# A change to a kernel

A Trainium2 kernel in Tile. Each change is traced through the code before it is run; then its result is given, and at the end why.

## The inputs

From the reference program:

~~~python
D_MODEL = 1024
BATCH = 1
SEQ = 256
DEPTH = 2
N_MIXERS = 2
N_ATTN_LAYERS = (DEPTH + 1) // 2
N_SSM_LAYERS = DEPTH // 2
HEAD_DIM = 64
N_HEADS = D_MODEL // (2 * HEAD_DIM)
Q_BLOCK = 128
REL_BUCKETS = 32
REL_MAX_DIST = 128
GROUP_CH = 16
GROUPS = D_MODEL // GROUP_CH
SSM_STATE = 64
SSM_CHUNK = 128
D_FF = 2816
FFN_RESIDUAL = 0.5
PLE_DIM = 256
N_NORMS = 8
RMS_EPS = 1e-6
NEG_INF = -1e30
DEPTH_2 = 1
N_Q_HEADS = 8
N_KV_HEADS = 2
WINDOW = 128
ATT_BLOCK = 128
N_BUCKETS = 32
MAX_DISTANCE = 128
REC_HEADS = 4
REC_KEY_DIM = 128
REC_VAL_DIM = 128
REC_CHUNK = 64
EPS = 1e-6
ATT_Q_W = N_Q_HEADS * HEAD_DIM
ATT_KV_W = N_KV_HEADS * HEAD_DIM
REC_K_W = REC_HEADS * REC_KEY_DIM
REC_V_W = REC_HEADS * REC_VAL_DIM
IN_W = ATT_Q_W + 2 * ATT_KV_W + 2 * REC_K_W + 2 * REC_V_W + 2 * D_MODEL
_drawn_inputs = setup_inputs
def setup_inputs(seed=0):
    out = dict(first_inputs(seed))
    for name, value in second_inputs(seed + 1).items():
        if name != "x":
            out[name + "_2"] = value
    return out
def setup_inputs(seed=0):
    import zlib
    import numpy as np
    out = dict(_drawn_inputs(seed))
    spreads = {}
    factors = {'ssm_lam_re': 64.0,
     'ssm_b_re': 2.856,
     'ssm_b_im': 2.865,
     'ssm_c_re': 2.846,
     'ssm_c_im': 2.875,
     'ssm_b_glu': 8.0,
     'rel_bias_2': 3.139,
     'norm_ffn1_2': 6.564,
     'norm_mix_2': 4.636,
     'attn_sinks_2': 64.0,
     'rec_norm_2': 34.198,
     'norm_ffn2_2': 6.859,
     'norm_ple_2': 64.0,
     'w_ple_gate_2': 2.921}
    for name, (base, spread) in spreads.items():
        noise = np.random.default_rng([zlib.crc32(name.encode()), seed]).standard_normal(out[name].shape)
        drawn = base * np.exp(spread * noise) if base else spread * noise
        out[name] = __import__('jax').numpy.asarray(drawn.astype(out[name].dtype))
    for name, factor in factors.items():
        out[name] = (out[name] * factor).astype(out[name].dtype)
    return out
~~~

## The kernel

This version passes the check below. Parts that the changes do not touch are left out, as marked.

~~~python
import math
from contextlib import ExitStack
import concourse.bass as bass
import concourse.tile as tile
from concourse import mybir
from concourse.masks import make_identity
F32 = mybir.dt.float32
F32R = mybir.dt.float32r
AF = mybir.ActivationFunctionType
ALU = mybir.AluOpType
PSUM = bass.MemoryType.PSUM
S = 256
D = 1024
FF = 2816
KD = D // 128
KF = FF // 128
RAW = 2
RING = 4
EPS = 1e-6
class Stream:
    def __init__(self, k):
        self.k = k
        self.src = []
        self.raw = {}
        self.hi = {}
        self.lo = {}
        self.loaded = 0
        self.split = 0
        self.used = 0
        self.pieces = self.hi_pieces = 1
        self.behind = []
        self.held = False
    def add(self, ap):
        self.src.append(ap)
        return len(self.src) - 1
    def cols(self, w, c0, n):
        v = w.rearrange("(k p) c -> p k c", p=128)
        nk = v.shape[1]
        per = 2048 // n
        ids = [self.add(v[:, k0:k0 + per, c0:c0 + n]) for k0 in range(0, nk, per)]
        return Block(self, ids, per, n)
    def rows(self, w, k0, nk):
        v = w.rearrange("(k p) c -> p k c", p=128)
        ids = [self.add(v[:, k:k + 2, :]) for k in range(k0, k0 + nk, 2)]
        return Block(self, ids, 2, v.shape[2])
    def load(self):
        i = self.loaded
        t = self.k.p_raw.tile([128, 2048], F32, tag="raw", name=f"raw{i}")
        s = self.src[i]
        n = 2 if i == 0 else s.shape[1]
        for a in range(0, s.shape[1], n):
            self.k.nc.sync.dma_start(out=t.rearrange("p (a b) -> p a b", b=s.shape[2])[:, a:a + n], in_=s[:, a:a + n])
        self.raw[i] = t
        self.loaded += 1
    def cut(self, hp=1):
        with ExitStack() as c:
            for i in self.behind:
                c.enter_context(self.k.tc.issue_after(i))
            self.cut_now(hp)
    def cut_now(self, hp=1):
        nc, i = self.k.nc, self.split
        hi = self.k.p_hl.tile([128, 2048], F32R, tag="whi", name=f"whi{i}")
        lo = self.k.p_hl.tile([128, 2048], F32R, tag="wlo", name=f"wlo{i}")
        raw = self.raw.pop(i)
        def parts(n):
            return [slice(o, o + 2048 // n) for o in range(0, 2048, 2048 // n)]
        for c in parts(max(hp, self.hi_pieces)):
            nc.scalar.activation(out=hi[:, c], in_=raw[:, c], func=AF.Copy)
        for c in parts(max(hp, self.pieces)):
            nc.vector.tensor_tensor(out=lo[:, c], in0=raw[:, c], in1=hi.bitcast(F32)[:, c], op=ALU.subtract)
        self.hi[i], self.lo[i] = hi, lo
        self.split += 1
    def pump(self, limit=None):
        if self.held:
            return
        n = len(self.src)
        while True:
            moved = False
            if self.loaded < n and self.loaded < self.split + RAW:
                self.load()
                moved = True
            if (self.split < self.loaded and self.split < self.used + RING
                    and (limit is None or self.split < limit)):
                self.cut()
                moved = True
            if not moved:
                return
    def done(self, i):
        assert i == self.used, (i, self.used)
        del self.hi[i], self.lo[i]
        self.used += 1
class Block:
    def __init__(self, st, ids, per, n):
        self.st, self.ids, self.per, self.n = st, ids, per, n
    def get(self, kt):
        i = self.ids[kt // self.per]
        assert i in self.st.hi, (i, self.st.split, self.st.used)
        o = (kt % self.per) * self.n
        return self.st.hi[i][:, o:o + self.n], self.st.lo[i][:, o:o + self.n]
    def done(self):
        for i in self.ids:
            self.st.done(i)
class K:
    def __init__(self, ctx, tc, ins, out):
# ... lines 105 to 107 left out
        self.p_raw = e(tc.tile_pool(name="rawp", bufs=RAW))
        self.p_hl = e(tc.tile_pool(name="hlp", bufs=RING))
        self.p_w = e(tc.tile_pool(name="w", bufs=2))
        self.p_acc = e(tc.tile_pool(name="acc", bufs=2, space=PSUM))
        self.p_mm = e(tc.tile_pool(name="mm", bufs=4, space=PSUM))
        self.p_d = e(tc.tile_pool(name="scratch", bufs=1, space=bass.MemoryType.DRAM))
        self.st = Stream(self)
# ... lines 115 to 143 left out
    def bias_rows(self):
        nc = self.nc
        tb, oh = self.tb, self.oh
        p = self.psum("tab")
# ... lines 148 to 161 left out
    def slot(self, tag, shape, dt=F32):
        return self.p_c.tile(shape, dt, tag=f"slot{tag}", name=f"slot{tag}")
    def psum(self, name="mm"):
        return self.p_mm.tile([128, 512], F32, tag="mm", name=name)
    def inv_root(self, out, ms):
        nc = self.nc
        nc.gpsimd.tensor_scalar(out=ms, in0=ms, scalar1=EPS, scalar2=None, op0=ALU.add)
        self.last_pow = nc.gpsimd.tensor_tensor(out=out, in0=ms, in1=self.nhalf[:, 0:ms.shape[1]], op=ALU.pow)
# ... lines 170 to 177 left out
    def add_normed(self, t, m, g, by, scale, acc=None):
# ... lines 179 to 189 left out
        nc.vector.scalar_tensor_tensor(out=self.x[t], in0=y, scalar=r, in1=self.x[t], op0=ALU.mult, op1=ALU.add)
# ... lines 191 to 195 left out
    def to_T(self, src, n, hi, lo):
        nc = self.nc
        for a in range(0, n, 4):
            m = min(4, n - a)
            p = self.psum("tp")
            for b in range(m):
                nc.tensor.transpose(p[:, b * 128:(b + 1) * 128], src[:, (a + b) * 128:(a + b + 1) * 128], self.ident)
            self.split3(p[:, 0:m * 128].rearrange("p (a b) -> p a b", b=128), hi[:, a:a + m, :], lo[:, a:a + m, :])
    def split3(self, src, hi, lo):
        nc = self.nc
        self.last_hi = nc.scalar.activation(out=hi, in_=src, func=AF.Copy)
        nc.vector.tensor_tensor(out=lo, in0=src, in1=hi.bitcast(F32), op=ALU.subtract)
# ... lines 208 to 214 left out
    def xs(self, out, blk, kts, t, x, start, stop, c0=0, n=None):
        mm = self.nc.tensor.matmul
        n = n or blk.n
        tk = slice(t * 128, t * 128 + 128)
        for j, (kw, kx) in enumerate(kts):
# ... lines 220 to 222 left out
            parts = [(slice(o, min(o + 512, n)), slice(c0 + o, c0 + min(o + 512, n))) for o in range(0, n, 512)]
# ... lines 224 to 234 left out
    def ws(self, out, blk, c0, kts, x):
        mm = self.nc.tensor.matmul
        for j, kt in enumerate(kts):
# ... lines 238 to 240 left out
            mm(out, wh[:, c0:c0 + 128], xh, start=first, stop=False)
            mm(out, wh[:, c0:c0 + 128], xl, start=False, stop=False)
            mm(out, wl[:, c0:c0 + 128], xh, start=False, stop=last)
class Stage:
# ... lines 245 to 262 left out
    def trans(self, t):
        k = self.k
        tk = slice(t * 128, t * 128 + 128)
# ... lines 266 to 278 left out
class FFN(Stage):
# ... lines 280 to 283 left out
    def plan(self):
        st = self.k.st
        self.blk = []
        for c in range(0, FF, 512):
            n = min(512, FF - c)
            self.blk.append((c, n, st.cols(self.w_in, c, n), st.cols(self.w_in, FF + c, n)))
        self.wo = [st.rows(self.w_out, kt, 2) for kt in range(0, KF, 2)]
    def start(self, t, mid=lambda: None):
        k, nc = self.k, self.k.nc
        if t == 0:
            self.gt = [k.slot(c, [128, n, S], F32R) for c, n in zip("ABCDEFG", (8, 8, 6, 6, 6, 6, 4))]
        c, n, bg, bu = self.blk[0]
        kts = [(i, i) for i in range(KD)]
        pg = k.psum("pg")
        k.st.pump()
        k.xs(pg, bg, kts, t, k.xT, True, True)
        t1 = self.gate(pg)
        if t == 1:
            bg.done()
        pu = k.psum("pu")
        k.xs_mid(pu, bu, t, mid)
        if t == 1:
            bu.done()
        full = k.p_w.tile([128, 512], F32, tag="full", name="full")
        nc.vector.tensor_tensor(out=full, in0=t1, in1=pu, op=ALU.mult)
        if t == 0:
            self.full0 = full
        else:
            for tt, f in ((0, self.full0), (1, full)):
                tk = slice(tt * 128, tt * 128 + 128)
                self.later.append(lambda f=f, tk=tk: k.to_T(f, 4, *[g[:, :, tk] for g in self.g_at(0, 4)]))
        k.st.pump()
    def first(self):
        k, nc = self.k, self.k.nc
        self.trans(0)
        with k.tc.issue_after(k.last_norm.ins):
            k.st.cut(4)
        self.gt = [k.slot(c, [128, n, S], F32R) for c, n in zip("ABCDEFG", (8, 8, 6, 6, 6, 6, 4))]
        c, n, bg, bu = self.blk[0]
        ps = []
        for b in (bg, bu):
            p = [k.psum("pf") for t in range(2)]
            for h in (0, 4):
                if b is not bg or h:
                    k.st.load()
                    k.st.cut(2)
                for t in range(2):
                    if t and not h and b is bg:
                        with k.tc.issue_after(k.last_hi.ins):
                            self.pre(1)
                        self.trans(1)
                    k.xs(p[t], b, [(i, i) for i in range(h, h + 4)], t, k.xT, h == 0, h == 4)
            b.done()
            ps.append(p)
            if b is bg:
                t1 = [self.gate(q) for q in p]
        k.st.pump()
        for t in range(2):
            f = k.p_w.tile([128, 512], F32, tag="full", name="full")
            k.last_mul = nc.vector.tensor_tensor(out=f, in0=t1[t], in1=ps[1][t], op=ALU.mult)
            tk = slice(t * 128, t * 128 + 128)
            self.later.append(lambda f=f, tk=tk: k.to_T(f, 4, *[g[:, :, tk] for g in self.g_at(0, 4)]))
        k.st.pump()
    def g_at(self, kt, n):
        a, b = kt // 8, kt // 6
        return self.gt[a][:, kt - 8 * a:kt - 8 * a + n, :], self.gt[3 + b][:, kt - 6 * b:kt - 6 * b + n, :]
    def gT(self, kt):
        h, l = self.g_at(kt, 1)
        return h[:, 0, :], l[:, 0, :]
    def gate(self, pg, w=512):
        k, nc = self.k, self.k.nc
        t1 = k.p_w.tile([128, 512], F32, tag="t1", name="t1", bufs=2)
        k.last_gate = nc.scalar.activation(out=t1[:, 0:w], in_=pg[:, 0:w], func=AF.Silu)
        return t1
    def pre(self, t):
# ... lines 359 to 361 left out
    def rest(self):
        k, nc = self.k, self.k.nc
        left = sum(2 * (n // 256) for _, n, _, _ in self.blk[1:]) + len(self.wo) - self.END
        for c, n, bg, bu in self.blk[1:]:
            k.st.pump()
            t1s = []
            for m in range(0, n, 256):
                p = k.psum("pg")
                for q in range(2):
                    k.ws(p[:, q * 256:(q + 1) * 256], bg, m + q * 128, range(KD), k.xT)
                t1s.append(self.gate(p))
# ... lines 373 to 376 left out
            bg.done()
            k.st.pump()
            for m in range(0, n, 256):
                p = k.psum("pu")
# ... lines 381 to 388 left out
            bu.done()
            k.st.pump()
        self.acc = [k.p_acc.tile([128, D], F32, tag="acc", name=f"acc{t}") for t in range(2)]
        nw = len(self.wo)
        for j in range(nw - self.END):
            k.st.pump()
            for t in range(2):
                k.xs(self.acc[t], self.wo[j], [(0, 2 * j), (1, 2 * j + 1)], t, self.gT, j == 0, False)
            self.wo[j].done()
            k.bg_step(left)
            left -= 1
        k.st.pump()
    def end(self, t, mid):
        k = self.k
        nw = len(self.wo)
        for j in range(nw - self.END, nw):
# ... lines 405 to 409 left out
            if t == 1:
                self.wo[j].done()
                k.st.pump()
    def epi(self, t):
        k, nc = self.k, self.k.nc
        a = self.acc[t]
        if self.g_post is None:
            nc.vector.scalar_tensor_tensor(out=k.x[t], in0=a, scalar=0.5, in1=k.x[t], op0=ALU.mult, op1=ALU.add)
# ... lines 418 to 421 left out
class PLE(Stage):
    PARTS = (slice(0, 512), slice(512, 768), slice(768, 1024))
# ... lines 424 to 427 left out
        st = self.k.st
# ... lines 429 to 434 left out
    def loads(self):
# ... lines 436 to 440 left out
        for t in range(2):
            tk = slice(t * 128, t * 128 + 128)
            k.to_T(self.pt[:, t, :], 2, self.ph[:, :, tk], self.pl[:, :, tk])
        self.pj = k.slot("A", [128, 2, D])
    def filler(self):
        k, nc = self.k, self.k.nc
        for t in range(2):
            for o in range(0, D, 512):
                p = k.psum("pj")
                k.xs(p, self.wp, [(0, 0), (1, 1)], t, lambda kt: (self.ph[:, kt, :], self.pl[:, kt, :]), True, True, c0=o, n=512)
                nc.scalar.activation(out=self.pj[:, t, o:o + 512], in_=p, func=AF.Copy)
        self.wp.done()
        k.st.pump()
    def mid(self):
        self.trans(1)
    def start(self, t, mid=lambda: None):
# ... lines 457 to 459 left out
        k.st.pump()
    def end(self, t, mid):
        k = self.k
        if t == 1 and self.g_post is None:
            self.acc.append([k.psum("pz")[:, 0:c.stop - c.start] for c in self.PARTS])
# ... lines 465 to 469 left out
        for j, b in enumerate(self.wg):
# ... lines 471 to 473 left out
            if t == 1:
                b.done()
                k.st.pump()
    def epi(self, t):
        k, nc = self.k, self.k.nc
        a = self.acc[t]
        if self.g_post is None:
            th = k.p_w.tile([128, D], F32, tag="sq", name="thg", bufs=1)
            for n, c in enumerate(self.PARTS):
                nc.scalar.activation(out=th[:, c], in_=a[n] if t else a[:, c], func=AF.Tanh, scale=0.5)
                nc.vector.scalar_tensor_tensor(out=th[:, c], in0=th[:, c], scalar=1.0, in1=self.pj[:, t, c], op0=ALU.add, op1=ALU.mult)
                nc.vector.scalar_tensor_tensor(out=k.x[t][:, c], in0=th[:, c], scalar=0.5, in1=k.x[t][:, c], op0=ALU.mult, op1=ALU.add)
# ... lines 486 to 489 left out
        nc.vector.scalar_tensor_tensor(out=m, in0=th, scalar=1.0, in1=self.pj[:, t], op0=ALU.add, op1=ALU.mult)
# ... lines 491 to 493 left out
class Diff(Stage):
# ... lines 495 to 498 left out
    def plan(self):
        st = self.k.st
        self.bv = [st.cols(self.w_qkv, 2048 + 512 * j, 512) for j in range(2)]
        self.bqk = []
        for j in range(2):
            self.bqk.append((st.cols(self.w_qkv, 512 * j, 512), st.cols(self.w_qkv, 1024 + 512 * j, 512)))
        self.wo = [st.rows(self.w_o, kt, 2) for kt in range(0, KD, 2)]
    def early(self):
# ... lines 507 to 514 left out
        nc.vector.tensor_reduce(out=e2, in_=pr, axis=mybir.AxisListType.X, op=ALU.add)
        nc.scalar.activation(out=e2, in_=e2, func=AF.Exp)
        self.lam = k.p_c.tile([128, 1], F32, name="lam")
        nc.vector.scalar_tensor_tensor(out=self.lam, in0=e2[:, 0:1], scalar=self.lam_init, in1=e2[:, 1:2], op0=ALU.add, op1=ALU.subtract)
        nc.vector.tensor_scalar(out=self.gsub, in0=self.gsub, scalar1=1.0 - self.lam_init, scalar2=None, op0=ALU.mult)
    def start(self, t, mid=lambda: None):
# ... lines 521 to 530 left out
        k.st.pump()
        for j in range(2):
            p = k.psum("pv")
            k.xs_mid(p, self.bv[j], t, mid if j else lambda: None)
            if t == 1:
                self.bv[j].done()
            nc.vector.tensor_copy(out=self.v[t][:, 512 * j:512 * j + 512], in_=p)
        k.st.pump()
    def qk_units(self):
        k, nc = self.k, self.k.nc
        for j in range(2):
            bq, bk = self.bqk[j]
            for m0 in (0, 2):
                acc = k.p_acc.tile([128, D], F32, tag="acc", name="qk")
                for which, blk in ((0, bq), (1, bk)):
                    for m in (m0, m0 + 1):
                        src = acc[:, (2 * which + m - m0) * 256:(2 * which + m - m0) * 256 + 256]
                        k.ws(src, blk, m * 128, range(KD), k.xT)
                        h = (4 * j + m) % 6
                        if m == 3:
                            blk.done()
                        if which == 0:
                            dst = self.qT[:, h, :].rearrange("p (t c) -> p t c", c=128)[:, :, ::-1]
                            nc.vector.tensor_scalar(out=dst, in0=src.rearrange("p (t c) -> p t c", c=128), scalar1=0.125, scalar2=None, op0=ALU.mult)
                        else:
                            nc.scalar.activation(out=self.kT[:, h, :], in_=src, func=AF.Copy)
                        yield
                        k.st.pump()
    def score(self, hs):
        k, nc = self.k, self.k.nc
        ps = [k.psum("s0"), k.psum("s1")]
        for m in range(2):
            r = slice(64 * m, 64 * m + 64)
            for i, h in enumerate(hs):
                q, kt = self.qT[r, h % 6, :], self.kT[r, h % 6, :]
                if len(hs) == 2:
                    nc.tensor.matmul(ps[m][:, 128 * i:128 * i + 128], q[:, 0:128], kt[:, 0:128], start=True, stop=True)
                else:
                    nc.tensor.matmul(ps[m][:, 0:256], q[:, 128:256], kt, start=True, stop=True)
        return ps
    def soft(self, n, hs, ps):
        k, nc = self.k, self.k.nc
        e = k.work["P"][:, 512 * (n % 2):512 * (n % 2) + 512]
        mx = k.p_w.tile([128, 4], F32, tag="mx", name="mx", bufs=2)
        sm = k.p_w.tile([128, 4], F32, tag="sm", name="sm", bufs=2)
        nh = len(hs)
        w = 256 // nh
        parts = []
        for m in range(2):
            for i, h in enumerate(hs):
                parts.append((e[:, 256 * m + w * i:256 * m + w * i + w], ps[m][:, w * i:w * i + w], self.bias[h // 4][:, 2 * (h % 4) + m, 256 - w:256], m * nh + i))
        for o, s, b, c in parts:
            nc.vector.tensor_tensor_reduce(out=o, in0=s, in1=b, scale=1.0, scalar=-3e38, op0=ALU.add, op1=ALU.max, accum_out=mx[:, c:c + 1])
        nc.vector.tensor_scalar(out=mx[:, 0:2 * nh], in0=mx[:, 0:2 * nh], scalar1=-1.0, scalar2=None, op0=ALU.mult)
        for o, s, b, c in parts:
            nc.scalar.activation(out=o, in_=o, func=AF.Exp, bias=mx[:, c:c + 1], accum_out=sm[:, c:c + 1])
        nc.vector.reciprocal(out=sm[:, 0:2 * nh], in_=sm[:, 0:2 * nh])
        nc.vector.tensor_scalar(out=sm[:, nh:2 * nh], in0=sm[:, nh:2 * nh], scalar1=self.lam, scalar2=None, op0=ALU.mult)
        for i in range(nh):
            a, b = parts[i][0], parts[nh + i][0]
# ... lines 591 to 593 left out
    def turn(self, e):
        k, nc = self.k, self.k.nc
        p = k.psum("aT")
# ... lines 597 to 601 left out
    def av(self, hs, aT, p):
        k, nc = self.k, self.k.nc
        nh = len(hs)
        c = [slice(128 * h, 128 * h + 128) for h in hs]
# ... lines 606 to 613 left out
        for i in range(nh):
            o = slice(128 * i, 128 * i + 128)
# ... lines 616 to 618 left out
        for i in range(nh):
            o = slice(128 * i, 128 * i + 128)
# ... lines 621 to 626 left out
    def back(self, hs, o):
        k, nc = self.k, self.k.nc
        p = k.psum("oT")
        nh = len(hs)
        for i in range(nh):
            nc.tensor.transpose(p[:, 128 * i:128 * i + 128], o[:, 128 * i:128 * i + 128], k.ident)
        hl = (self.oh, self.ol) if hs[0] < 4 else (k.xh, k.xl)
        tk = slice(0, 128) if nh == 2 else slice(128, 256)
        k.split3(p[:, 0:128 * nh].rearrange("p (a b) -> p a b", b=128), *[x[:, hs[0] % 4:hs[0] % 4 + nh, tk] for x in hl])
    UNITS = ((0, 1), (0,), (1,), (2, 3), (2,), (3,), (4, 5), (6, 7), (4,), (5,), (6,), (7,))
    def step(self, s, fill):
        st, n = self.now, len(self.UNITS)
        if s < n:
            hs = self.UNITS[s]
            st[s] = self.soft(s, hs, self.score(hs))
        for f in fill[0::2]:
            f()
        if 0 <= s - 1 < n:
            st[s - 1] = self.turn(st[s - 1])
        for f in fill[1::2]:
            f()
        if 0 <= s - 1 < n:
            st[s - 1] = self.av(self.UNITS[s - 1], *st[s - 1])
        if 0 <= s - 2 < n:
            self.back(self.UNITS[s - 2], st.pop(s - 2))
    def out(self, j, t):
        k = self.k
        k.xs(self.acc[t], self.wo[j], [(0, 2 * j), (1, 2 * j + 1)], t, self.oT, j == 0, j == 3)
        if t == 1:
            self.wo[j].done()
            k.st.pump()
    def rest(self):
        k = self.k
        k.st.pieces, k.st.hi_pieces = 4, 2
        self.now = {}
        u = self.qk_units()
        def q():
            next(u)
        for _ in range(4):
            q()
        for s in range(6):
            self.step(s, [q, q])
        next(u, None)
        self.acc = [k.p_acc.tile([128, D], F32, tag="acc", name=f"acc{t}") for t in range(2)]
        self.step(6, [lambda: self.out(0, 0)])
        self.step(7, [lambda: self.out(1, 0)])
        self.step(8, [])
        self.step(9, [])
        k.st.pieces, k.st.hi_pieces = 1, 1
    def end(self, t, mid):
        if t == 0:
            self.out(2, 0)
            self.out(3, 0)
        else:
            for s in range(10, 14):
                self.step(s, [lambda j=s - 10: self.out(j, 1)] if s < 13 else [])
                if s == 12:
                    mid()
            self.out(3, 1)
    def epi(self, t):
        k, nc = self.k, self.k.nc
        a = self.acc[t]
        if t == 0:
            self.gp = k.gain(self.g_post)
        k.add_normed(t, a, self.gp, 1.0, 1.0)
class SSM(Stage):
    def __init__(self, k, g_pre, names, g_post):
        super().__init__(k)
        self.g_pre, self.g_post = g_pre, g_post
        (self.lam_re, self.lam_im, self.log_dt, self.b_re, self.b_im, self.c_re, self.c_im, self.d,
         self.w_glu, self.b_glu) = [k.i[n][0] for n in names]
    def plan(self):
        st = self.k.st
        v = self.w_glu.rearrange("(k p) c -> p k c", p=128)
        self.half = []
        self.ids = []
        for h in range(2):
            ids = [st.add(v[:, k0:k0 + 4, c0:c0 + 512]) for k0 in (0, 4) for c0 in (512 * h, 1024 + 512 * h)]
            self.half.append((Block(st, ids[0::2], 4, 512), Block(st, ids[1::2], 4, 512)))
            self.ids.append(ids)
    def early(self):
        k, nc = self.k, self.k.nc
        self.cst = k.p_c.tile([128, 512 + 96 + 64 + 32 + 1], F32, name="ssmc")
        c = self.cst
        self.cG, self.cV = [c[:, o:o + 256].rearrange("p (a j s) -> p a j s", a=2, s=4) for o in (0, 256)]
        self.bG, self.bV, self.bM, self.bW, self.bP = [k.work[n] for n in "GVMWP"]
        for x in (self.bG, self.bV, self.bM, self.bP):
            nc.vector.memset(x, 0.0)
        raw = self.bP
        for h in range(2):
            for r in (64 * h, 64 * h + 32):
                nc.gpsimd.dma_start(out=raw[r:r + 1, :].rearrange("p (a c) -> p a c", a=2),
                                    in_=self.b_glu.rearrange("(a h c) -> h a c", a=2, h=2)[h:h + 1])
        self.brow = br = k.p_c.tile([128, D], F32R, name="brow")
        nc.scalar.activation(out=br, in_=raw, func=AF.Copy)
        for r in (slice(32, 64), slice(96, 128)):
            nc.gpsimd.tensor_tensor(out=br[r], in0=raw[r], in1=br[r].bitcast(F32), op=ALU.subtract)
        self.fh, self.fl, self.r4 = c[:, 512:544], c[:, 544:576], c[:, 576:608]
        self.iota, self.dcol, self.hpi = c[:, 608:672], c[:, 672:704], c[:, 704:705]
        self.bc = k.p_c.tile([128, 384], F32, tag="bc", name="ssmbc")
        self.opA = k.p_d.tile([128, 8, 2048], F32, name="opA")
        self.opB = k.p_d.tile([128, 8, 1536], F32, name="opB")
    def cmul(self, o, a, b, t):
        tt = self.k.nc.vector.tensor_tensor
        tt(out=t[0], in0=a[0], in1=b[0], op=ALU.mult)
        tt(out=t[1], in0=a[1], in1=b[1], op=ALU.mult)
        tt(out=o[0], in0=t[0], in1=t[1], op=ALU.subtract)
        tt(out=t[0], in0=a[0], in1=b[1], op=ALU.mult)
        tt(out=t[1], in0=a[1], in1=b[0], op=ALU.mult)
        tt(out=o[1], in0=t[0], in1=t[1], op=ALU.add)
    def frac(self, o, x, t):
        nc = self.k.nc
        nc.vector.tensor_scalar(out=t, in0=x, scalar1=12582912.0, scalar2=None, op0=ALU.add)
# ... lines 740 to 747 left out
    def prep(self):
# ... lines 749 to 766 left out
        p = k.psum("ssmT")
# ... lines 768 to 784 left out
        tt(out=u, in0=u, in1=v, op=ALU.add)
        nc.vector.reciprocal(out=u, in_=u)
        ts(out=v, in0=li, scalar1=-1.0, scalar2=None, op0=ALU.mult)
        ts(out=co, in0=ar, scalar1=-1.0, scalar2=None, op0=ALU.add)
# ... lines 789 to 805 left out
        ts(out=self.fh, in0=f, scalar1=6144.0, scalar2=None, op0=ALU.add)
# ... lines 807 to 811 left out
    def unit(self, kt):
        k, nc = self.k, self.k.nc
        tt, cp = nc.vector.tensor_tensor, nc.scalar.copy
        bc, sj = self.bc, slice(4 * kt, 4 * kt + 4)
# ... lines 816 to 825 left out
        H = [(slice(64 * g, 64 * g + 64), g) for g in range(2)]
        p = k.psum("cT")
# ... lines 828 to 841 left out
        for r, g in H:
            tt(out=G[r, 0, :, :, g, :], in0=P[0][r, 0], in1=P[0][r, 1], op=ALU.subtract)
            tt(out=G[r, 1, :, :, g, :], in0=P[1][r, 0], in1=P[1][r, 1], op=ALU.add)
# ... lines 845 to 854 left out
        row = self.iota.unsqueeze(1).to_broadcast([128, 4, 64])
# ... lines 856 to 866 left out
        for a in range(2):
            pw = k.psum("W")
# ... lines 869 to 873 left out
        pk = k.psum("K")
# ... lines 875 to 881 left out
        r = slice(96, 128)
        kd = self.bM[r, 896:1024].rearrange("p (j c) -> p j c", c=32)
        tt(out=kd, in0=k.ident[r, 96:128].unsqueeze(1).to_broadcast([32, 4, 32]), in1=self.dcol[r, sj].unsqueeze(2).to_broadcast([32, 4, 32]), op=ALU.mult)
        tt(out=k4[r], in0=k4[r], in1=kd, op=ALU.add)
# ... lines 886 to 906 left out
        self.op_load(2, "T")
    def pre(self, t):
        k = self.k
        if t == 0:
            self.gain()
            self.xn = {}
        r = k.rstd(k.x[t])
        self.xn[t] = k.p_w.tile([128, D], F32, tag="xn", name="xn")
        for q in range(4):
            c = slice(256 * q, 256 * q + 256)
            o = self.xn[t][:, c].rearrange("p (c r) -> p r c", r=8)
            a, b = [x[:, c].rearrange("p (r c) -> p r c", r=8) for x in (k.x[t], self.g)]
            last = k.nc.vector.scalar_tensor_tensor(out=o, in0=a, scalar=r, in1=b, op0=ALU.mult, op1=ALU.mult)
        if t == 1:
            k.st.behind = [k.last_square.ins, last.ins]
            k.st.held = False
    def trans(self, t):
        k, nc = self.k, self.k.nc
        if t == 0:
            self.ops["W"].append(k.slot("F", [128, D]))
            self.op_load(2, "W")
            a = k.slot("A", [128, 2, D])
            self.xf = [a[:, 0], a[:, 1], k.slot("G", [128, D]), k.slot("C", [128, D])]
        for q in range(4):
            eng = (nc.sync, nc.gpsimd)[q % 2]
            eng.dma_start(out=self.xf[q][32 * t:32 * t + 32].rearrange("p (s c) -> p s c", s=4), in_=self.xn[t][:, 256 * q:256 * q + 256])
        if t == 0:
            return
        k.st.pump(k.st.split + 2)
        k.st.held = True
        for q in range(4):
            p = k.psum("tp")
            for r in range(8):
                nc.tensor.transpose(p[:, 64 * r:64 * r + 64], self.xf[q][0:64, r::8], k.ident[0:64, 0:64])
            eng = nc.vector.tensor_copy if q % 2 else nc.scalar.copy
            eng(out=self.U[:, 2 * q:2 * q + 2].rearrange("p k a c -> p (k a c)"), in_=p)
        self.hT = k.slot("C", [128, 3, 2, 4, 64])
        self.ops["VM"].append(k.slot("A", [128, 1536]))
        self.op_load(2, "VM")
    def front(self, kt):
        k, nc = self.k, self.k.nc
        tt = nc.vector.tensor_tensor
        W, T = self.ops["W"][kt % 3], self.ops["T"][kt % 3]
        p = k.psum("Wu")
        def wu(a, P):
            w = self.wide(P)
            nc.tensor.matmul(p[:, 256 * a + 64 * P:256 * a + 64 * (P + w)], W[:, 512 * a + 128 * P:512 * a + 128 * P + 128],
                             self.U[:, kt, P:P + w, :], start=True, stop=True)
        def pair(x):
            return x.rearrange("p (a c) -> p a c", a=2)
        def swap(x):
            return pair(x)[:, ::-1, :]
        def chain():
            self.op_load(kt + 3, "W")
            R, sin = T[:, 0:256], T[:, 512:1024]
            cos = T[:, 256:512].unsqueeze(1).to_broadcast([128, 2, 256])
            m1 = k.p_w.tile([128, 512], F32, tag="t1", name="m1", bufs=2)
# ... lines 964 to 969 left out
            tt(out=z, in0=m1, in1=m2, op=ALU.add)
            for a in range(2):
                h = slice(256 * a, 256 * a + 256)
                i = nc.vector.tensor_tensor_scan(out=zs[:, h], data0=R, data1=z[:, h], initial=0.0, op0=ALU.mult, op1=ALU.add)
# ... lines 974 to 979 left out
            tt(out=X, in0=m3, in1=m4, op=ALU.add)
# ... lines 981 to 986 left out
    def back(self, g):
        k, nc = self.k, self.k.nc
        p = k.psum("Y")
# ... lines 990 to 997 left out
        def post():
# ... lines 999 to 1003 left out
            ks, i = slice(2 * g, 2 * g + 2), 0
# ... lines 1005 to 1010 left out
            hi = k.xh[:, ks, :].rearrange("p k (c s) -> p k s c", s=4)
            lo = k.xl[:, ks, :].rearrange("p k (c s) -> p k s c", s=4)
            k.split3(hT, hi, lo)
        return [lambda q=q, P=P: y(q, P) for q in range(2) for P in range(4)] + [post]
    def start(self, t, mid=lambda: None):
        k = self.k
        mid()
        k.st.pump()
# ... lines 1019 to 1032 left out
            while j < len(b) and j * n < (i + 1) * len(b):
                b[j]()
                j += 1
    def glu(self, half, t, g):
        k, nc = self.k, self.k.nc
        if (half, t) not in self.z:
            self.z[half, t] = self.two_banks()
        z = self.z[half, t]
        def bias():
            r = slice(64 * half, 64 * half + 64)
            for n in range(2):
                nc.tensor.matmul(z[n], self.ones[r, :], self.brow[r, 512 * n:512 * n + 512], start=True, stop=False)
        def part(x, n, b):
            k.xs(z[n], b, [(x, x)], t, k.xT, False, x == KD - 1)
        return [bias] * (g == 0) + [lambda x=x, n=n, b=b: part(x, n, b) for x in (2 * g, 2 * g + 1) for n, b in enumerate(self.half[half])]
    def two_banks(self):
        if len(self.z) == 2:
            return [self.k.psum(n) for n in ("z1", "z2")]
        acc = self.k.p_acc.tile([128, D], F32, tag="acc", name="z")
        return [acc[:, 0:512], acc[:, 512:1024]]
    def out_half(self, half, t):
        k, nc = self.k, self.k.nc
        if half == 0:
            self.m = getattr(self, "m", []) + [k.p_w.tile([128, D], F32, tag="xn", name="m")]
        z1, z2 = self.z[half, t]
        th = k.p_w.tile([128, 512], F32, tag="th", name="th", bufs=1)
        nc.scalar.activation(out=th, in_=z2, func=AF.Tanh, scale=0.5)
        nc.vector.scalar_tensor_tensor(out=self.m[t][:, 512 * half:512 * half + 512], in0=th, scalar=1.0, in1=z1, op0=ALU.add, op1=ALU.mult)
    def half_done(self, half, g):
        if g % 2:
            for i in self.ids[half][g - 1:g + 1]:
                self.k.st.done(i)
    def rest(self):
        k, st = self.k, self.k.st
        st.pieces = 4
        self.run(self.front(0), self.front(1))
        first = self.ids[0][-1] + 1
        st.behind = [self.first_scan]
        st.held = False
        st.pump(first)
        st.behind = []
        self.run(self.front(2), self.front(3), self.back(0))
        for g in range(3):
            glu = self.glu(0, 0, g) + self.glu(0, 1, g)
            s5 = self.back(g + 1)
            if g < 2:
                s5 = s5 + self.front(2 * g + 4) + self.front(2 * g + 5)
            self.mix(s5, glu)
            self.half_done(0, g)
            st.pump(None if g else first)
        self.run(self.glu(1, 0, 0), self.glu(1, 0, 1))
        for t in range(2):
            self.run(self.glu(0, t, 3))
            self.out_half(0, t)
        self.half_done(0, 3)
        st.pieces = 1
        st.pump()
    def end(self, t, mid):
        if t == 0:
            self.run(self.glu(1, 1, 0))
        for g in range(1 if t else 2, 4):
            if g == 3:
                mid()
            self.run(self.glu(1, t, g))
            if t:
                self.half_done(1, g)
                self.k.st.pump()
    def epi(self, t):
        k, nc = self.k, self.k.nc
        self.out_half(1, t)
        if t == 0:
            self.gp = k.gain(self.g_post)
        k.add_normed(t, self.m[t], self.gp, 0.5, 0.5, k.p_acc.tile([128, D], F32, tag="acc", name="squares"))
class Hybrid(Stage):
    def __init__(self, k):
        super().__init__(k)
        i = k.i
        self.g_pre = i["norm_mix_2"][0]
        self.w_in, self.wa, self.wr, self.w_out = i["w_in_2"][0], i["w_att_proj_2"][0], i["w_rec_proj_2"][0], i["w_out_2"][0]
    def plan(self):
        st, w = self.k.st, self.w_in
        self.b_ri, self.b_rg = st.cols(w, 1792, 512), st.cols(w, 2304, 512)
        self.b_aq, self.b_kv = st.cols(w, 0, 512), st.cols(w, 512, 256)
        self.b_rf, self.b_rq = st.cols(w, 1280, 512), st.cols(w, 768, 512)
        self.b_a = [(st.cols(w, 2816 + 512 * j, 512), st.cols(self.wa, 512 * j, 512)) for j in range(2)]
        self.b_gb = [st.cols(w, 3840 + 512 * j, 512) for j in range(2)]
        self.b_yb = [st.cols(self.wr, 512 * j, 512) for j in range(2)]
        self.wo = [st.rows(self.w_out, kt, 2) for kt in range(0, KD, 2)]
    def early(self):
# ... lines 1122 to 1133 left out
        tt(out=mx, in0=c[:, 0:4], in1=c[:, 4:8], op=ALU.add)
        nc.vector.reciprocal(out=mx, in_=mx)
        tt(out=self.lb, in0=c[:, 0:4], in1=mx, op=ALU.mult)
        nc.vector.tensor_scalar(out=self.olb, in0=self.lb, scalar1=-1.0, scalar2=1.0, op0=ALU.mult, op1=ALU.add)
    def start(self, t, mid=lambda: None):
# ... lines 1139 to 1147 left out
        k.st.pump()
        p = k.psum("ri")
        k.xs(p, self.b_ri, kts, t, k.xT, True, True)
        nc.scalar.activation(out=self.v[t], in_=p, func=AF.Copy)
        p = k.psum("rg")
# ... lines 1153 to 1155 left out
        nc.vector.scalar_tensor_tensor(out=self.gs[t].rearrange("p (h c) -> p h c", h=4), in0=th.rearrange("p (h c) -> p h c", h=4), scalar=1.0,
                                       in1=self.grec.unsqueeze(1).to_broadcast([128, 4, 128]), op0=ALU.add, op1=ALU.mult)
        if t == 1:
            self.b_ri.done()
            self.b_rg.done()
# ... lines 1161 to 1163 left out
        k.st.pump()
    def qkv(self):
# ... lines 1166 to 1178 left out
        self.b_aq.done()
        k.st.pump()
        p = k.psum("kv")
        k.ws(p[:, 0:256], self.b_kv, 0, range(KD), k.xT)
        k.ws(p[:, 256:512], self.b_kv, 128, range(KD), k.xT)
        self.b_kv.done()
# ... lines 1185 to 1188 left out
        k.st.pump()
        p = k.psum("av")
# ... lines 1191 to 1193 left out
    def score(self, h):
# ... lines 1195 to 1198 left out
        r = slice(64 * (h % 2), 64 * (h % 2) + 64)
        q, kt = self.qT[r, h // 2, :], self.kT[r, h // 4, :]
        p = k.psum("s")
# ... lines 1202 to 1204 left out
    def soft(self, h, p):
# ... lines 1206 to 1209 left out
        parts = ((slice(0, 256), self.bias[:, h % 4, :], 0), (slice(256, 384), self.bias[:, h % 4, 128:256], 1))
        for c, b, n in parts:
            nc.vector.tensor_tensor_reduce(out=e[:, c], in0=p[:, c], in1=b, scale=1.0, scalar=-3e38, op0=ALU.add, op1=ALU.max, accum_out=mx[:, n:n + 1])
# ... lines 1213 to 1217 left out
        nc.vector.tensor_tensor(out=sm[:, 0:2], in0=sm[:, 0:2], in1=mx[:, 2:4], op=ALU.add)
# ... lines 1219 to 1222 left out
    def turn(self, h, e):
        k, nc = self.k, self.k.nc
        p = k.psum("aT")
# ... lines 1226 to 1230 left out
    def value(self, h, aT):
        k, nc = self.k, self.k.nc
        if h % 2 == 0:
            self.po = k.psum("oT")
        r = slice(64 * (h % 2), 64 * (h % 2) + 64)
        vc = slice(64 * (h // 4), 64 * (h // 4) + 64)
# ... lines 1237 to 1242 left out
    def attention(self, units):
        self.oh, self.ol = self.k.slot("C", [128, 4, S], F32R), self.k.slot("D", [128, 4, S], F32R)
        self.k.tc.keep_in_program_order(self.k.nc.scalar.preload_act_table_set("natural_log_exp_and_others"))
        st = {}
# ... lines 1247 to 1252 left out
        for _ in units:
            pass
    def rfq_units(self):
# ... lines 1256 to 1259 left out
        for which, blk in ((0, self.b_rf), (1, self.b_rq)):
            acc = k.p_acc.tile([128, D], F32, tag="acc", name="rfq")
            for m in range(4):
                k.ws(acc[:, 256 * m:256 * m + 256], blk, 128 * m, range(KD), k.xT)
                if m == 3:
                    blk.done()
# ... lines 1266 to 1272 left out
                k.st.pump()
    def gates(self, h0, src):
# ... lines 1275 to 1281 left out
        for h in range(2):
            c = slice(256 * h, 256 * h + 256)
            ts(out=s[:, c], in0=s[:, c], scalar1=self.olb[:, h0 + h:h0 + h + 1], scalar2=self.lb[:, h0 + h:h0 + h + 1], op0=ALU.mult, op1=ALU.add)
        kk = self.kk[:, h0:h0 + 2, :].rearrange("p h c -> p (h c)")
        ts(out=kk, in0=s, scalar1=-1.0, scalar2=1.0, op0=ALU.mult, op1=ALU.add)
# ... lines 1287 to 1290 left out
        nc.vector.tensor_tensor_scan(out=self.b[:, h0:h0 + 2, :].rearrange("p h c -> p (h c)"), data0=r, data1=s, initial=0.0, op0=ALU.mult, op1=ALU.add)
    def recurrence(self):
# ... lines 1293 to 1295 left out
        for hp in range(2):
            hs = slice(2 * hp, 2 * hp + 2)
# ... lines 1298 to 1305 left out
            def cross(x, y, lev):
                p = k.psum("lev")
                for n in range(4):
                    c = slice(128 * n, 128 * n + 128)
# ... lines 1310 to 1312 left out
            for lev, m in enumerate((32, 16, 8, 4, 2, 1)):
# ... lines 1314 to 1317 left out
                L, R = slice(0, m), slice(m, 2 * m)
# ... lines 1319 to 1341 left out
            p = k.psum("kT")
            for n in range(4):
                c = slice(128 * n, 128 * n + 128)
# ... lines 1345 to 1347 left out
            pu, pv = k.psum("u02"), k.psum("u1")
            for h in range(2):
                vc = slice(128 * (2 * hp + h), 128 * (2 * hp + h) + 128)
# ... lines 1351 to 1353 left out
            for h in range(2):
                nc.vector.tensor_copy(out=sts[h][0], in_=pu[:, 256 * h:256 * h + 128])
                for c, u in ((1, pv[:, 128 * h:128 * h + 128]), (2, pu[:, 256 * h + 128:256 * h + 256])):
                    nc.vector.scalar_tensor_tensor(out=sts[h][c], in0=sts[h][c - 1], scalar=dec[:, 4 * h + c:4 * h + c + 1], in1=u, op0=ALU.mult, op1=ALU.add)
            yield
            p = k.psum("rec")
            for h in range(2):
                vc = slice(128 * (2 * hp + h), 128 * (2 * hp + h) + 128)
                for t in range(2):
                    o = slice(128 * (2 * h + t), 128 * (2 * h + t) + 128)
# ... lines 1364 to 1374 left out
            for n in range(4):
                c = slice(128 * n, 128 * n + 128)
# ... lines 1377 to 1379 left out
            for h in range(2):
                for t in range(2):
                    n = 2 * h + t
                    c = slice(128 * n, 128 * n + 128)
# ... lines 1384 to 1388 left out
            p = k.psum("recT")
            for n in range(4):
                c = slice(128 * n, 128 * n + 128)
                nc.tensor.transpose(p[:, c], rec[:, c], k.ident)
            k.split3(p.rearrange("p (h c) -> p h c", h=2), self.rh[:, hs, :], self.rl[:, hs, :])
    def gate_units(self):
        k, nc = self.k, self.k.nc
        self.mA, self.thb = [], []
        for j in range(2):
            m_a = k.slot("EF"[j], [128, 4, S]) if j == 0 else k.p_w.tile([128, D], F32, tag="gain", name="mA", bufs=2).rearrange("p (a b) -> p a b", b=S)
            self.mA.append(m_a)
            for n, blk in enumerate(self.b_a[j]):
                acc = k.p_acc.tile([128, D], F32, tag="acc", name="ga")
                for m in range(4):
# ... lines 1403 to 1407 left out
                    if m == 3:
                        blk.done()
                    if m % 2:
# ... lines 1411 to 1414 left out
                        else:
                            nc.vector.scalar_tensor_tensor(out=dst, in0=dst, scalar=1.0, in1=src, op0=ALU.add, op1=ALU.mult)
                    k.st.pump()
                    yield
        self.att_used = True
        for j in range(2):
            thb = k.p_w.tile([128, D], F32, tag=("gain", "xn")[j], name="thb", bufs=2).rearrange("p (a b) -> p a b", b=S)
            self.thb.append(thb)
            acc = k.p_acc.tile([128, D], F32, tag="acc", name="gb")
            for m in range(4):
                k.ws(acc[:, 256 * m:256 * m + 256], self.b_gb[j], 128 * m, range(KD), k.xT)
                if m == 3:
                    self.b_gb[j].done()
                if m % 2:
                    nc.scalar.activation(out=thb[:, m - 1:m + 1, :], in_=acc[:, 256 * m - 256:256 * m + 256].rearrange("p (a b) -> p a b", b=S), func=AF.Tanh, scale=0.5)
                k.st.pump()
                yield
        self.ybs = []
        for j in range(2):
            self.ybs.append(k.p_acc.tile([128, D], F32, tag="acc", name="yb"))
# ... lines 1435 to 1448 left out
    def rest(self):
# ... lines 1450 to 1464 left out
        for _ in units:
            pass
        for j in range(2):
            for m in range(4):
                self.yb(j, m, 1)
                if m == 3:
                    self.b_yb[j].done()
                if m % 2:
                    src = self.ybs[j][:, 256 * m - 256:256 * m + 256].rearrange("p (a b) -> p a b", b=S)
                    ms = slice(m - 1, m + 1)
                    f = k.p_w.tile([128, 512], F32, tag="full", name="mg", bufs=2).rearrange("p (a b) -> p a b", b=S)
                    nc.vector.scalar_tensor_tensor(out=f, in0=self.thb[j][:, ms, :], scalar=1.0, in1=src, op0=ALU.add, op1=ALU.mult)
                    nc.vector.tensor_tensor(out=f, in0=f, in1=self.mA[j][:, ms, :], op=ALU.add)
                    k.split3(f, k.xh[:, 4 * j + m - 1:4 * j + m + 1, :], k.xl[:, 4 * j + m - 1:4 * j + m + 1, :])
            k.st.pump()
        self.acc = [k.p_acc.tile([128, D], F32, tag="acc", name=f"acc{t}") for t in range(2)]
    def end(self, t, mid):
        k = self.k
        for j, b in enumerate(self.wo):
# ... lines 1484 to 1486 left out
            if t == 1:
                b.done()
                k.st.pump()
    def epi(self, t):
        k, nc = self.k, self.k.nc
        nc.vector.scalar_tensor_tensor(out=k.x[t], in0=self.acc[t], scalar=0.5, in1=k.x[t], op0=ALU.mult, op1=ALU.add)
class Final(Stage):
# ... lines 1494 to 1498 left out
    def trans(self, t):
# ... lines 1500 to 1510 left out
        a, b = slice(0, 512), slice(512, 1024)
        r = k.p_w.tile([128, 1], F32, tag="rstd", name="rstd", bufs=2)
        nc.gpsimd.tensor_scalar(out=r, in0=ss[:, 0:1], scalar1=ss[:, 1:2], scalar2=EPS, op0=ALU.add, op1=ALU.add)
        nc.gpsimd.tensor_tensor(out=r, in0=r, in1=ss[:, 2:3], op=ALU.add)
# ... lines 1515 to 1519 left out
def stages(k, names):
    i = k.i
    mk = {
# ... lines 1523 to 1536 left out
        "raw": lambda: Final(k, None),
# ... lines 1538 to 1552 left out
def body(ctx, tc, ins, out, names):
# ... lines 1554 to 1560 left out
    k.st.load()
# ... lines 1562 to 1565 left out
    for n, s in enumerate(sts):
        s.loads()
        if prev is None:
# ... lines 1569 to 1571 left out
            else:
                k.st.pump()
# ... lines 1574 to 1594 left out
        if prev is None and not isinstance(s, FFN):
            for _ in k.bg:
# ... lines 1597 to 1610 left out
def kernel(**inputs):
# ... lines 1612 to 1617 left out
    for name in inputs:
        a = _np.ascontiguousarray(inputs[name])
        arrays[f"in_{name}_dram"] = a
        ins[name] = nc.dram_tensor(f"in_{name}_dram", a.shape, mybir.dt.from_np(a.dtype), kind="ExternalInput").ap()
# ... lines 1622 to 1626 left out
~~~

## The check

Each version is built for the chip and then run in the instruction-level simulator with its race detector on. The run must end, and the outputs must be finite and agree with the reference within bounds. A version can fail by a data race, a semaphore race, a deadlock, NaN or inf, wrong values, a read of memory that it has not written, or a refusal by the build. The simulator fills memory that was never written with NaN and refuses most reads of bytes that still belong to an earlier tile. Tile gives a tile its slot at its first write; tiles of one tag take their slots in the order in which the code first writes them, while other ready work may be reordered; a deadlock over slots is found when the kernel is built.

## Change 1, to the kernel above

~~~diff
--- before.py
+++ after.py
@@ -558,7 +558,8 @@
                         k.st.pump()
     def score(self, hs):
         k, nc = self.k, self.k.nc
-        ps = [k.psum("s0"), k.psum("s1")]
+        ps = k.psum("s")
+        ps = [ps[:, 0:256], ps[:, 256:512]]
         for m in range(2):
             r = slice(64 * m, 64 * m + 64)
             for i, h in enumerate(hs):
~~~

### Trace

1. The diff has one hunk, in `Diff.score`. The two tiles `k.psum("s0")` and `k.psum("s1")` become one `k.psum("s")`, and `ps` becomes two column views of it, `ps[:, 0:256]` and `ps[:, 256:512]`. It touches pool `mm` (tag "mm", `bufs=4`, space PSUM), the matmul outputs in `score`, and the reads `ps[m][...]` in `soft`. No explicit semaphore, input shape or DRAM access changes.

2. Does the new tile hold everything? `psum` returns `[128, 512]` F32, which is 2048 bytes per partition, one bank. The views take bytes 0-1023 and 1024-2047. With `hs=(0,1)`, `ps[m][:, 128 * i:128 * i + 128]` covers columns 0-127 and 128-255 of each view. With one head, `ps[m][:, 0:256]` covers a whole view. All writes stay in range and are disjoint.

3. Does `soft` read only what was written? For two heads `w = 128`, and `ps[m][:, w * i:w * i + w]` reads the blocks just described. For one head `w = 256` and it reads columns 0-255 of each view. Every element read has a writer in the same unit, for the first unit `(0,1)`, a middle one `(2,)` and the last `(7,)`. The index `m * nh + i` is unchanged. NaN from unwritten columns is excluded.

4. Can slots run out? Each call now takes one "mm" slot where it took two. Slots are assigned in order of first write, so the later `turn` and `back` tiles come earlier in that order. Each `score` tile is fully consumed by the `tensor_tensor_reduce` calls, whose output goes to `k.work["P"]`. The demand shrinks and the printed lines show no new wait cycle.

5. Do the start flags damage a neighbour in the shared bank? Each printed matmul has `start=True, stop=True`, so the second clears the has_written bits of the whole bank over the quadrants it writes. The Trainium skill's PSUM page says that bits and not data are cleared. No later matmul in `score` accumulates onto the earlier columns, so finished blocks survive. This gives no wrong sum.

6. Which part of the PE array does each matmul use? `r = slice(64 * m, 64 * m + 64)` gives partitions 0-63 for `m=0` and 64-127 for `m=1`, for both `self.qT[r, ...]` and `self.kT[r, ...]`. The contraction is 64 deep. By the Trainium skill's TensorE page the row position follows the operands' start partition: row tile 0 for `m=0` and row tile 64 for `m=1`. The output starts at partition 0 and has 128 partitions, so both writes cover all four quadrants.

7. Run the first unit, `hs=(0,1)`. Two matmuls from row tile 0 write columns 0-127 and 128-255 of bank X, then two from row tile 64 write columns 256-383 and 384-511 of the same bank X. Before the change the second pair went to another bank, because two live tiles never share one. In the middle unit `(2,)` and the last `(7,)` there is one 256-column matmul per row tile, again in one bank.

8. Does anything order the second pair behind the first? All are on `nc.tensor`, with no instruction between them that waits on the first pair. Tile gives two TensorE instructions in one tensor queue order only, and that is stated to be insufficient across row tiles. Queue order does not keep the writes apart, since matmuls of different row groups run concurrently in the array. The PSUM page says two TensorE writes from different row tiles of one tiling mode into one bank × quadrant raise `PSUM_COLLISION`, at 4 or more fp32 columns per matmul. Here each has 128 or 256 columns. Disjoint columns do not help, since the conflict is by bank and quadrant.

9. Is there a line elsewhere that closes this? `recurrence` takes `pu, pv = k.psum("u02"), k.psum("u1")`; its matmul lines are left out, so it settles nothing. In `score` itself there is no manual dependency and no intervening reader. The `soft` reads wait for the writes but come after both row tiles, so they separate nothing. The suspicion stands.

10. Weighing: shapes, coverage, slots and start flags close. What remains is unordered writes from row tiles 0 and 64 into one bank, met at the first `score` call and repeated in every unit. The values alone might still come out right in the simulator, so the forecast depends on the detector following row-tile bank conflicts. The expected first failure is a PSUM bank conflict, reported as a data race.

Verdict before the run: it fails with a data race (chance of passing: 13 in 100).

### Result

The version failed with a data race.

~~~text
PsumBankConflict: PSUM bank conflict (core 0): PE WRITE(s_2311) and the earlier PE WRITE(s_2311) both use PSUM bank 4, partitions 0-31, and nothing orders them: the earlier instruction is PE instruction #1528 and engine PE is only synchronized with PE instructions through #1523. PSUM collision: two Tensor Engine matmuls from different row tiles (stationary operands at SBUF partitions 0 and 64, tiling mode 64x128) write the same PSUM bank quadrant (partitions 0-127 and 0-127) without ordering. The PE array runs different row tiles of one tiling mode concurrently; on trn2 this is NRT error 1004 (PSUM_COLLISION) at 4 or more fp32 columns per matmul and silently wrong sums at 1-2 columns.
Prior Instruction I-2313 :  PE Matmult wait:S[Activation_49]>=138 out=[dt.float32@s_2311_set+128:[[512, 128], [1, 128]]] in=[dt.float32@slotD_2062_set+256:[[1536, 64], [1, 128]], dt.float32@slotC_2061_set+256:[[1536, 64], [1, 128]]] start_tensor_calc=True stop_tensor_calc=True tile_size=(64, 128) tile_position=(0, 0) 
Current Instruction I-2314 :  PE Matmult out=[dt.float32@s_2311_set+256:[[512, 128], [1, 128]]] in=[dt.float32@slotD_2062_set+98304:[[1536, 64], [1, 128]], dt.float32@slotC_2061_set+98304:[[1536, 64], [1, 128]]] start_tensor_calc=True stop_tensor_calc=True tile_size=(64, 128) tile_position=(64, 0) 
~~~

## Trying a fix

Step 8 found this fault. The message's I-2313, at tile position (0, 0), and I-2314, at (64, 0), write columns 128-255 and 256-383 of `s_2311`, bank 4, with only queue order between them. A repair must put a completed read of the `m=0` half between the row tiles while keeping one bank.

~~~diff
--- before.py
+++ after.py
@@ -561,5 +561,5 @@
         ps = k.psum("s")
         ps = [ps[:, 0:256], ps[:, 256:512]]
-        for m in range(2):
+        def write(m):
             r = slice(64 * m, 64 * m + 64)
             for i, h in enumerate(hs):
@@ -569,7 +569,8 @@
                 else:
                     nc.tensor.matmul(ps[m][:, 0:256], q[:, 128:256], kt, start=True, stop=True)
-        return ps
-    def soft(self, n, hs, ps):
-        k, nc = self.k, self.k.nc
+        return ps, write
+    def soft(self, n, hs, scores):
+        k, nc = self.k, self.k.nc
+        ps, write = scores
         e = k.work["P"][:, 512 * (n % 2):512 * (n % 2) + 512]
         mx = k.p_w.tile([128, 4], F32, tag="mx", name="mx", bufs=2)
@@ -579,8 +580,9 @@
         parts = []
         for m in range(2):
+            write(m)
             for i, h in enumerate(hs):
                 parts.append((e[:, 256 * m + w * i:256 * m + w * i + w], ps[m][:, w * i:w * i + w], self.bias[h // 4][:, 2 * (h % 4) + m, 256 - w:256], m * nh + i))
-        for o, s, b, c in parts:
-            nc.vector.tensor_tensor_reduce(out=o, in0=s, in1=b, scale=1.0, scalar=-3e38, op0=ALU.add, op1=ALU.max, accum_out=mx[:, c:c + 1])
+            for o, s, b, c in parts[m * nh:]:
+                nc.vector.tensor_tensor_reduce(out=o, in0=s, in1=b, scale=1.0, scalar=-3e38, op0=ALU.add, op1=ALU.max, accum_out=mx[:, c:c + 1])
         nc.vector.tensor_scalar(out=mx[:, 0:2 * nh], in0=mx[:, 0:2 * nh], scalar1=-1.0, scalar2=None, op0=ALU.mult)
         for o, s, b, c in parts:
~~~

The `m=0` reductions wait for row tile 0's matmuls, and the `m=1` matmuls come after those reads in code, so Tile's same-bank tracking between engines makes them wait. Each reduction still runs once, in the same order, and one slot serves a unit. The remaining risk is that disjoint columns get no dependency, or that the new PE wait meets a slot cycle; the reductions depend only on earlier work, so both look unlikely. Chance of passing: 86 in 100.

The patched version passed the check.

The pass confirms that the reads between the row tiles order the two writes, with one score bank per unit kept. The build found no slot deadlock, and the values passed the check in the simulator; the patched version was not run on a chip. The word "must" before the patch is too strict: a completed read between the row tiles is one way to order the writes, and a wait on the completion of the first row tile's matmuls would order them as well. The fault is cured by a real dependency. Given up is any overlap of the `m=1` matmuls with the `m=0` matmuls or reductions, which two banks allowed.

## Why change 1 failed

Writes from different row tiles of one tiling mode into one PSUM bank and quadrant need an ordering stronger than queue order, even at disjoint columns. The rule stands on the PSUM page of the Trainium skill. Before the change, two live tiles gave each row tile its own bank.

A chip would be harmed too (not run): the page measures error 1004 at 4 or more fp32 columns per matmul, and these have 128 or 256.

The trace in hindsight. Step 8 decided it, resting on the row tiles of step 6 and the shared bank of step 7. The recount agrees: 2048 bytes in the tile, blocks at columns 0, 128, 256 and 384 in the first unit, and 256 columns per matmul in a single-head unit.

The result settles step 10's doubt whether the detector follows row-tile bank conflicts: it does. It also bears on step 4, since the build produced a program and so found no slot deadlock. Whether the failing version's values would have come out right stays open; the patched version's did in the simulator. Step 9 noted that the matmul lines of `recurrence` are left out and drew nothing from them.

To carry over. When a change packs matmul outputs into one PSUM tile, check the start partitions of the operands: outputs from different row tiles of one tiling mode that cover the same quadrant need separate banks or an ordering stronger than queue order, even when their columns are disjoint.
